# A change to a kernel

A Trainium2 kernel in raw Bass. Each change is traced through the code before it is run; then its result is given, and at the end why.

## The inputs

From the reference program:

~~~python
D_MODEL = 1024
BATCH = 1
SEQ = 256
DEPTH = 2
CTX_LEN = 256
GRID_W = 64
DIFF_HEADS = 4
DIFF_HD = 64
DIFF_VD = 2 * DIFF_HD
MLA_HEADS = 8
MLA_NOPE = 64
MLA_ROPE = 32
MLA_VD = 64
MLA_Q_RANK = 384
MLA_KV_RANK = 256
FOURIER_GROUPS = 4
FOURIER_GROUP_DIM = 128
N_BRANCHES = 3
D_FF = 2816
Q_BLOCK = 128
ROPE_BASE = 10000.0
RMS_EPS = 1e-6
N_MOD = 9
DIFF_Q_W = DIFF_HEADS * 2 * DIFF_HD
DIFF_V_W = DIFF_HEADS * DIFF_VD
FOURIER_W = FOURIER_GROUPS * FOURIER_GROUP_DIM
MLA_OUT_W = MLA_HEADS * MLA_VD
IN_SIZES = (DIFF_Q_W, DIFF_Q_W, DIFF_V_W, MLA_Q_RANK, MLA_KV_RANK, MLA_ROPE, FOURIER_W, N_BRANCHES * D_MODEL)
IN_WIDTH = sum(IN_SIZES)
kernel_name = 'hybrid_diff_mla_fourier_macaron_dit'
_drawn_inputs = setup_inputs
def setup_inputs(seed: int = 0) -> dict:
    key = jax.random.key(seed)
    ks = jax.random.split(key, 24)
    def nrm(k, shape, s):
        return jax.random.normal(k, shape, jnp.float32) * s
    def gain(k, shape):
        return 1.0 + 0.02 * jax.random.normal(k, shape, jnp.float32)
    return {
        'x': nrm(ks[0], (BATCH, SEQ, D_MODEL), 1.0),
        'c': nrm(ks[1], (BATCH, D_MODEL), 1.0),
        'ctx': nrm(ks[2], (BATCH, CTX_LEN, D_MODEL), 1.0),
        'c_ctx': nrm(ks[3], (D_MODEL,), 1.0),
        'ada_w': nrm(ks[4], (DEPTH, D_MODEL, N_MOD * D_MODEL), 0.5 * D_MODEL ** -0.5),
        'ada_b': nrm(ks[5], (DEPTH, N_MOD * D_MODEL), 0.02),
        'norm_g': gain(ks[6], (DEPTH, 3, D_MODEL)),
        'ffn_w_in': nrm(ks[7], (DEPTH, 2, D_MODEL, 2 * D_FF), D_MODEL ** -0.5),
        'ffn_w_out': nrm(ks[8], (DEPTH, 2, D_FF, D_MODEL), D_FF ** -0.5),
        'w_in': nrm(ks[9], (DEPTH, D_MODEL, IN_WIDTH), D_MODEL ** -0.5),
        'diff_lambda': nrm(ks[10], (DEPTH, 4, DIFF_HD), 0.1),
        'diff_subln_g': gain(ks[11], (DEPTH, DIFF_VD)),
        'mla_q_norm_g': gain(ks[12], (DEPTH, MLA_Q_RANK)),
        'mla_w_uq': nrm(ks[13], (DEPTH, MLA_Q_RANK, MLA_HEADS * (MLA_NOPE + MLA_ROPE)), MLA_Q_RANK ** -0.5),
        'mla_kv_norm_g': gain(ks[14], (DEPTH, MLA_KV_RANK)),
        'mla_w_ukv': nrm(ks[15], (DEPTH, MLA_KV_RANK, MLA_HEADS * (MLA_NOPE + MLA_VD)), MLA_KV_RANK ** -0.5),
        'w_branch_diff': nrm(ks[16], (DEPTH, DIFF_V_W, D_MODEL), DIFF_V_W ** -0.5),
        'w_branch_mla': nrm(ks[17], (DEPTH, MLA_OUT_W, D_MODEL), MLA_OUT_W ** -0.5),
        'w_branch_fourier': nrm(ks[18], (DEPTH, FOURIER_W, D_MODEL), FOURIER_W ** -0.5),
        'w_out': nrm(ks[19], (DEPTH, D_MODEL, D_MODEL), D_MODEL ** -0.5),
        'final_norm_g': gain(ks[20], (D_MODEL,)),
    }
def setup_inputs(seed=0):
    import zlib
    import numpy as np
    out = dict(_drawn_inputs(seed))
    spreads = {}
    factors = {'norm_g': 6.937,
     'diff_lambda': 8.0,
     'diff_subln_g': 8.0,
     'mla_q_norm_g': 8.0,
     'mla_w_uq': 2.765,
     'mla_kv_norm_g': 8.0,
     'final_norm_g': 2.957}
    for name, (base, spread) in spreads.items():
        noise = np.random.default_rng([zlib.crc32(name.encode()), seed]).standard_normal(out[name].shape)
        drawn = base * np.exp(spread * noise) if base else spread * noise
        out[name] = __import__('jax').numpy.asarray(drawn.astype(out[name].dtype))
    for name, factor in factors.items():
        out[name] = (out[name] * factor).astype(out[name].dtype)
    return out
~~~

## The kernel

This version passes the check below. Parts that the changes do not touch are left out, as marked.

~~~python
import math
from contextlib import ExitStack, nullcontext
import concourse.bass as bass
from concourse import mybir
import numpy as np
F32 = mybir.dt.float32
F32R = mybir.dt.float32r
ACT = mybir.ActivationFunctionType
ALU = mybir.AluOpType
AX_X = mybir.AxisListType.X
ds = bass.ds
P = 128
D_MODEL, SEQ, CTX_LEN, DEPTH, GRID_W = 1024, 256, 256, 2, 64
TOK = CTX_LEN + SEQ
DC = D_MODEL // P
# ... lines 16 to 18 left out
DIFF_HEADS, DIFF_HD = 4, 64
# ... lines 20 to 22 left out
QC, KVC = Q_RANK // P, KV_RANK // P
FG = 4
NB = 3
# ... lines 26 to 29 left out
RAW = 2
H = 1024
F_HALVES = [12, 10]
HALF = SEQ // 2 + 1
MODT = N_MOD * DC
ADA_JOBS = DEPTH * MODT // 4
ADA_FIRST = 4
# ... lines 37 to 43 stand in the diff
FREE_NX = 4
ROPES = [("q", 0), ("k", 0), ("q", 1), ("k", 1), ("q", 2), ("q", 3), ("k", 2), ("k", 3)]
A_Q23, A_K23, A_V, A_L, A_F, A_KVV = 2, 3, 4, 6, 9, 12
A_UK = [[11, *range(14, 21)], [11, 14, 15, 17, 19, 21, 23, 25]]
A_GATE = [16, 18, 20, 22, 24, 26, 27, 28]
EARLY = 2 * len(A_GATE)
# ... lines 50 to 56 left out
def unit_plan():
# ... lines 58 to 61 left out
    def add(kind, n, w, counted=1):
# ... lines 63 to 67 left out
    def ffn(l, k):
        for part, nf in enumerate(F_HALVES):
            first = 0
            if part == 0:
# ... lines 72 to 74 left out
                first = 2
# ... lines 76 to 85 left out
        for kind, n, w in (("proj", 8, (1024, 1024)), ("kr", 1, (1024, 1024)), ("proj", 2, (1024, 1024)),
                           ("uk", 1, (QC * P, KVC * P)), ("kvv", 2, (256, 256))):
# ... lines 88 to 107 left out
SLOTS = UP_SLOTS + DC + F_HALVES[1]
def ada_vs(a):
    return (0,) if a >= ADA_LATENT else (0, 1)
def ada_plan():
    slots, number, ends = {}, {}, {}
    for ffn, jobs in ADA_RANGES.items():
        ops = [(a, kc, v) for a in jobs for kc in range(DC) for v in ada_vs(a)]
        first = [-(-s * len(ops) // SLOTS) for s in range(SLOTS + 1)]
        slots[ffn] = [ops[first[s]:first[s + 1]] for s in range(SLOTS)] + [[]] * DC
        for s in range(SLOTS):
            for op in slots[ffn][s]:
                number[op] = len(number) + 1
# ... lines 120 to 125 stand in the diff
def build(nc, A):
    M = MARKS
    with ExitStack() as ctx:
        def sb(name, shape, dt=F32):
            return ctx.enter_context(nc.sbuf_tensor(name, shape, dt))
        def sem(name):
            return ctx.enter_context(nc.semaphore(name))
# ... lines 133 to 135 left out
        raw = sb("w_raw", [P, RAW, 2, H])
        wh = sb("w_hi", [P, 2, 2, H], F32R)
        wl = sb("w_lo", [P, 2, 2, H], F32R)
        R = sb("split_scratch", [P, 13312], F32R)
        S = sb("scratch", [P, 8192])
# ... lines 141 to 143 left out
        cz = sb("c_columns", [P, DC, 32])
        turned_sum = sb("ada_turned_sum", [P, 2, 4])
        ident = sb("ident", [P, P])
        mean = sb("mean_weights", [P, len(MEANS), 2])
        mean_x = sb("mean_weights_x", [P, 14])
# ... lines 149 to 155 stand in the diff
        gsub = sb("gain_sub", [P, DEPTH])
        gq = sb("gain_q", [P, DEPTH * QC])
        gkv = sb("gain_kv", [P, DEPTH * KVC])
        vec = sb("vectors", [P, DC, 2])
        amul = sb("norm_scale", [P, 2, DC])
# ... lines 161 to 170 left out
        ps = ctx.enter_context(nc.psum_tensor("ps", [P, 8, 512], F32))
        B_RB2, B_ADA, B_ST, B_RB = 4, 5, 6, 7
        B_TR, B_O, B_S = 6, 7, 2
# ... lines 174 to 177 left out
        def v(ap, pat, **k):
            return ap.rearrange(pat, **k)
# ... lines 180 to 186 left out
        X = x[:].rearrange("p c n -> p (c n)")
        T = {("q", 0): 0, ("q", 1): 512, ("k", 0): 1024, ("k", 1): 1536,
             ("q", 2): 2048, ("q", 3): 2560, ("k", 2): 3072, ("k", 3): 3584}
        T = {k: X[:, a:a + 512] for k, a in T.items()}
# ... lines 191 to 212 left out
        MK = v(R[:, 4096:6144], "p (b z n) -> p b z n", b=2, z=2)
        MQ = v(R[:, 6144:8192], "p (b z n) -> p b z n", b=2, z=2)
        YFh, YFl = (v(R[:, a:a + 2048], "p (c n) -> p c n", c=4) for a in (4096, 6144))
        YMh, YMl = (v(R[:, a:a + 2048], "p (c n) -> p c n", c=4) for a in (8192, 10240))
        MG = v(S[:, 4096:8192], "p (m n) -> p m n", m=DC)
        sig = v(SA[:, 0:1024], "p (b n) -> p b n", b=2)
        prod = v(SA[:, 1024:2048], "p (b n) -> p b n", b=2)
        out_y = v(SC, "p (m n) -> p m n", m=DC)
        uh, ul = (v(R[:, a:a + DC * (SEQ + 2)], "p (c n) -> p c n", c=DC) for a in (1024, 7168))
        plain_x, plain_y = (lambda c, k=k: nx[:, k + c % 2, (LAT, CTX)[c // 2 % 2]] for k in (0, 2))
# ... lines 223 to 228 stand in the diff
        scale_ready = sem("scale_ready")
        lam_ready = sem("lam_ready")
        lam_exp = sem("lam_exp")
        first_sq_ready = sem("first_sq_ready")
        first_sum_ready = sem("first_sum_ready")
        consts_loaded = sem("consts_loaded")
        tables_loaded = sem("tables_loaded")
        out_stored = sem("out_stored")
        hi_ready = sem("hi_ready")
        split_ready = sem("split_ready")
        half_used = sem("half_used")
# ... lines 240 to 271 left out
        sig_ready = sem("sig_ready")
        merge_ready = sem("merge_ready")
        x_saved = sem("x_saved")
# ... lines 275 to 281 stand in the diff
        csq_ready = sem("csq_ready")
        cacc_ready = sem("cacc_ready")
        osq_ready = sem("osq_ready")
# ... lines 285 to 287 left out
        plain_hi = sem("plain_hi")
        plain_ready = sem("plain_ready")
# ... lines 290 to 296 stand in the diff
        khi_ready = sem("khi_ready")
        qhi_ready = sem("qhi_ready")
# ... lines 299 to 329 left out
        sel = ada_rows[:, 0:P]
# ... lines 331 to 344 left out
        def evac(l, name):
            return len(EVACS) * l + EVACS.index(name) + 1
# ... lines 347 to 358 left out
        def is_plain(l, k):
            return (l, k) == (DEPTH - 1, 2)
        def up_units(l, k, part, planned=True):
            m = M[("up", l, k, part)]
            plain = PLAIN - 2 if is_plain(l, 2 * k) and part == 0 and not planned else 0
# ... lines 364 to 373 left out
        def head_at(l, t):
            per = len(item_list(l, 1)[0])
# ... lines 376 to 379 left out
        def gate_at(l, t):
            n = t - 1
            return (att(l, A_GATE[n // 2]), n % 2, n) if l == DEPTH - 1 and 0 <= n < EARLY else None
        def merge_pieces(l):
            m = M[("merge", l)]
            if l < DEPTH - 1:
# ... lines 386 to 391 stand in the diff
        def _(sp):
            at = {k: 0 for k in KINDS}
            W = (1024, 1024)
# ... lines 395 to 418 stand in the diff
                    sp.wait_ge(ada_done, n - 3 if n < 7 else 3)
                elif n == 6:
                    sp.wait_ge(stat_done, 1)
                sp.dma_start(dst, A["ada"][n]).then_inc(loaded, 16)
            sp.dma_start(vec[:], A["vec"]).then_inc(c_loaded, 16)
            for k in range(2):
                half = slice(4 * k, 4 * k + 4)
                sp.dma_start(x[:, half, :], A["x"][:, half, :]).then_inc(x_loaded[k], 16)
            load_ada(0)
            load_ada(1)
            load_units(0, [("up", W)] * 2)
# ... lines 430 to 441 stand in the diff
                for part, nf in enumerate(F_HALVES):
                    units = up_units(l, k, part)
                    load_units(units[0][0], [("up", W)] * len(units))
                    load_units(M[("down", l, k, part)]["u"], [(f"dn{part}", (nf * 64,) * 2)] * DC)
            for l in range(DEPTH):
# ... lines 447 to 449 left out
                sp.wait_ge(psum_free, FREE + M[("pre", l, 1)]["q"])
                kept = slice(0, TOK) if l < DEPTH - 1 else LAT
                sp.dma_start(saved[:, :, kept], x[:, :, kept]).then_inc(x_saved, 16)
                load_range(att(l, A_V), att(l, A_UK[0][4]))
                sp.wait_ge(ylo_ready, FREE_NX + chunks_before(l) + QC + KVC)
                sp.dma_start(DFT_D, A["dft"][:, 0:256]).then_inc(tables_loaded, 16)
                sp.wait_ge(ydlo_ready, DIFF_HEADS * (l + 1))
                sp.dma_start(SD[:, 1024:2048], A["dft"][:, 256:1280]).then_inc(tables_loaded, 16)
                ahead = M[("merge", l)]["u"] + (6 if l < DEPTH - 1 else EARLY // 2 + 2)
                load_range(att(l, A_UK[0][4]), ahead)
# ... lines 460 to 471 stand in the diff
                sp.wait_ge(out_ready, k + 1)
                sp.dma_start(A["out"][:, half, :], out_y[:, half, :]).then_inc(out_stored, 16)
            sp.wait_ge(out_stored, 32)
        @block.tensor
        def _(pe):
            done = dict(norm=0, group=0, chunk=0, item=0, pair=0, head=0, four=0, weights=0)
            def half(u, h, i=0, per=0):
                pe.wait_ge(split_ready, 2 * u + h + 1 + i * (2 * per))
            def pair_free(q, i=0, per=0):
                pe.wait_ge(psum_free, FREE + q - 1 + i * per)
# ... lines 482 to 508 left out
            def ada_sums(a):
# ... lines 510 to 513 left out
                nc.tensor.matmul(ps[:, B_ADA, 0:32], sel, folded[:, a % 2, :], start=True, stop=True).then_inc(rows_done, 1)
# ... lines 515 to 680 left out
            def ffn(l, k):
                both = l < DEPTH - 1 or k == 0
                cols = width(both)
                slot = 0
# ... lines 685 to 723 left out
            def piece(l, name, part=0, parts=1):
# ... lines 725 to 727 left out
                if name in BANK_BEFORE and part == 0:
                    pe.wait_ge(evacuated, evac(l, BANK_BEFORE[name]))
# ... lines 730 to 747 left out
            def tokens(u, b, k, hi, lo, part=0, parts=1):
# ... lines 749 to 751 left out
                for t in (2 * b, 2 * b + 1) if parts == 1 else (2 * b + part,):
                    rows = slice(t * P, (t + 1) * P)
                    out = ps[:, b, (t % 2) * 256:(t % 2) * 256 + 256]
                    for h in range(2):
                        for kk in range(k // 2):
# ... lines 757 to 760 left out
                            ins = nc.tensor.matmul(out, hi[:, c, rows], wl[:, u % 2, h, w], start=False, stop=False)
                            ins = nc.tensor.matmul(out, lo[:, c, rows], wh[:, u % 2, h, w],
                                                   start=False, stop=(c == k - 1))
                if part == parts - 1:
                    if b == 0:
# ... lines 766 to 778 stand in the diff
                    ins = nc.tensor.transpose(ps[:, B_TR, kc * P:(kc + 1) * P], src[:, kc * P:(kc + 1) * P], ident[:])
                ins.then_inc(tr_done, 1)
            def outputs(a, g, nk, rows, vcols):
# ... lines 782 to 787 left out
            def diff_attention(l):
                items, pairs = item_list(l, DIFF_HEADS)
                a0, g0 = done["item"], done["pair"]
                def scores(t):
# ... lines 792 to 797 left out
                    if t < 2:
                        pe.wait_ge(evacuated, evac(l, "q23.1" if t else "k01.1"))
                    q_hi, q_lo = Qh[:, h, col:col + P], Ql[:, h, col:col + P]
                    k_hi, k_lo = Kh[:, h, 0:nk], Kl[:, h, 0:nk]
                    for n, (q_, k_) in enumerate(((q_hi, k_hi), (q_lo, k_hi), (q_hi, k_lo))):
                        for m in range(2):
                            rows = slice(64 * m, 64 * m + 64)
                            ins = nc.tensor.matmul(ps[:, b + m, 0:nk], q_[rows], k_[rows],
                                                   start=(n == 0), stop=(n == 2), tile_position=(64 * m, 0))
# ... lines 807 to 819 stand in the diff
                    if t >= 3 and items[t - 3][2] == 1:
                        h, g, _, _, nk = items[t - 3]
                        pe.wait_ge(evacuated, evac(l, f"v{h // 2}.1"))
                        outputs(a0 + t - 3, g0 + g, nk, slice(0, P), slice(h * P, (h + 1) * P))
# ... lines 824 to 856 left out
            def mla_head(l, i):
# ... lines 858 to 862 left out
                for h, cols, k, hi, lo in ((0, width(l < DEPTH - 1), QC, CNh, CNl), (1, slice(0, TOK), KVC, CKh, CKl)):
                    if i == 1:
                        pe.wait_ge(evacuated, evac(l, f"kvv1.{h}"))
# ... lines 866 to 872 left out
            def mla_attention(l):
# ... lines 874 to 915 left out
                if l == DEPTH - 1:
                    pe.wait_ge(gate_taken, EARLY)
# ... lines 918 to 955 left out
            for l in range(DEPTH):
# ... lines 957 to 960 left out
                    norm_and_pair(l, 0)
                ffn(l, 0)
# ... lines 963 to 976 stand in the diff
                mla_attention(l)
                fourier(l)
                m = M[("merge", l)]
# ... lines 980 to 1025 left out
        def _(act):
            done = dict(norm=0, nt=0, y=0, item=0, pair=0, four=0, chain=0)
            def link(ins):
                done["chain"] += 1
                ins.then_inc(act_chain, 1)
                act.wait_ge(act_chain, done["chain"])
            def round_half(u, h, i=0, per=0, n=1):
                if u + i * per >= len(UNITS):
# ... lines 1034 to 1045 stand in the diff
            def used(u, h, i=0, per=0):
                act.wait_ge(half_used, 2 * u + h + 1 + i * (2 * per))
            def load_quarter(q):
                act.dma_start(*ada_quarter(q)).then_inc(quarter_loaded[q % 4], 16)
            def ada_loads(ffn, slot):
                for a, kc, v_ in ADA_OPS[ffn][slot - 1] if ffn in ADA_OPS and slot else ():
                    q = 4 * (a - ADA_FIRST) + kc // 2
                    if kc % 2 and v_ == ada_vs(a)[-1] and q + 4 < 4 * (ADA_JOBS - ADA_FIRST):
                        act.wait_ge(ada_added, ADA_NO[a, kc, v_])
                        load_quarter(q + 4)
            def ada_stage(a):
                act.wait_ge(ada_turned, a)
                act.wait_ge(ada_done, 2 * a + 2)
                nc.scalar.copy(ada_rows[:], ps[:, B_ADA, :]).then_inc(ada_staged, 1)
# ... lines 1060 to 1072 left out
            def x_norm(l, k):
# ... lines 1074 to 1076 left out
                act.wait_ge(half_used, 2 * M[("pre", l, k)]["u"])
# ... lines 1078 to 1121 left out
            def hidden(u, q, f, fl, cols):
# ... lines 1123 to 1129 left out
                nc.scalar.copy(hh[:, fl, cols], ht[:, b, cols]).then_inc(hhi_ready, 1)
            def plain_norm(l, k):
# ... lines 1132 to 1136 left out
                def rounded(j):
                    act.wait_ge(psum_free, FREE + m["q"] + j + 1)
                    nc.scalar.copy(hh[:, j, LAT], ht[:, (m["f"] + j) % 2, LAT]).then_inc(hhi_ready, 1)
# ... lines 1140 to 1145 left out
                def chunk_hi(c):
                    nc.scalar.copy(xnh[:, c, LAT], plain_y(c)).then_inc(yhi_ready, 1)
# ... lines 1148 to 1175 left out
            def ffn(l, k):
                both = l < DEPTH - 1 or k == 0
                cols = width(both)
                pre = M[("pre", l, 2 * k)]
                for j in range(0 if is_plain(l, 2 * k) else 2):
                    hidden(pre["u"] + j, pre["q"] + j, pre["f"] + j, j, cols)
                if (l, k) == (0, 0):
                    act.wait_ge(ada_turned, ADA_FIRST)
                    act.dma_start(sel, A["sel"]).then_inc(sel_loaded, 16)
                slot = 0
# ... lines 1186 to 1192 left out
            def tile(t, c):
                return t[:, c, :] if isinstance(c, int) else t[:, ds(c, 1), :].rearrange("p a n -> p (a n)")
            def final_gain(c):
                nc.scalar.activation(out_y[:, c, :], x[:, c, LAT], ACT.Copy, scale=gfin[:, c:c + 1]).then_inc(gain_ready, 1)
            def down(m, cols, final, ffn=None, slot=0, plain=False):
# ... lines 1198 to 1206 left out
                for first, n in ([(0, 1), (4, 1)] if end else [(0, DC // 4)]):
                    for i in range(n):
                        for j in range(first, first + 4):
# ... lines 1210 to 1214 left out
                            late = plain and c == DC - 1
# ... lines 1216 to 1222 left out
                            if plain:
                                nc.scalar.activation(uh[:, c, 0:SEQ], x[:, c, LAT], ACT.Copy,
                                                     scale=amul[:, S_X, c:c + 1]).then_inc(plain_hi, 1)
                            if late:
# ... lines 1227 to 1233 stand in the diff
                before, pre = M[("wout", l)] if k == 2 else M[("down", l - 1 + k, 1 - k, 1)], M[("pre", l, k)]
                n, u, q, d = norm_after(before), pre["u"], pre["q"], before["d"]
                t0 = l * MODT + 3 * k * DC
# ... lines 1237 to 1243 left out
                def scaled(cols, s_, c):
# ... lines 1245 to 1252 left out
                    nc.scalar.copy(xnh[:, c, cols], nx[:, 2 + c % 2, cols]).then_inc(yhi_ready, 1)
# ... lines 1254 to 1281 left out
            def copy_transposed(a, g, t, nk):
# ... lines 1283 to 1285 left out
                nc.scalar.copy(WT[:, g % 2, 0:nk // P, t * P:(t + 1) * P],
                               ps[:, B_TR, 0:nk].rearrange("p (k n) -> p k n", n=P)).then_inc(wt_ready, 1)
            def take(l, name, dst, cols, bank, scale=1.0):
                kind, h = name.split(".")
                used(att(l, {"q01": 0, "k01": 1, "q23": A_Q23, "k23": A_K23, "F0": A_F, "F1": A_F + 1}[kind]), int(h))
                nc.scalar.activation(dst, ps[:, bank, cols], ACT.Copy, scale=scale).then_inc(evacuated, 1)
# ... lines 1292 to 1296 left out
            def take_values(l, name):
                n, b = int(name[-3]), int(name[-1])
                u, first = (att(l, A_V + n), 4 * l + n) if name[0] == "v" else (att(l, A_KVV + n), 4 * l + 2 + n)
                if b == 0:
                    act.wait_ge(tokens_done, first + 1)
                else:
                    used(u, 1)
                nc.scalar.copy(Vt[:, 2 * b:2 * b + 2, 256 * n:256 * n + 256],
                               ps[:, b, :].rearrange("p (t n) -> p t n", t=2)).then_inc(evacuated, 1)
            def round_qk(l, n):
                kind, h = ROPES[n]
                act.wait_ge(rot_used, len(ROPES) * l + n + 1)
                cols = slice(0, TOK) if kind == "k" else width(l < DEPTH - 1)
                nc.scalar.copy((Qh if kind == "q" else Kh)[:, h, cols], T[kind, h][:, cols]).then_inc(qhi_ready, 1)
            def latent(l, name):
# ... lines 1312 to 1320 left out
                nc.scalar.copy(CQ[:, n, cols], ps[:, h, cols]).then_inc(evacuated, 1)
# ... lines 1322 to 1348 left out
            def between(l):
# ... lines 1350 to 1353 left out
                def hi(dst, src, c):
                    act.wait_ge(y_ready, done["y"] + 1)
                    nc.scalar.copy(dst[:, c], src[:, c]).then_inc(yhi_ready, 1)
# ... lines 1357 to 1435 left out
            for l in range(DEPTH):
# ... lines 1437 to 1468 left out
                for c in range(4):
                    act.wait_ge(turned_back, 4 * l + c + 1)
                    nc.scalar.copy(YMh[:, c, cols], ps[:, B_Y[c], cols]).then_inc(ymhi_ready, 1)
# ... lines 1472 to 1474 left out
                for t in range(len(jobs) + 2):
# ... lines 1476 to 1481 left out
                    if 1 <= t <= len(jobs):
# ... lines 1483 to 1485 left out
                        nc.scalar.copy(Sin[:, (t - 1) % 2, 0:HALF], ps[:, 6 + (t - 1) % 2, 0:HALF]).then_inc(sin_taken, 1)
                    if t >= 2:
                        g, sc_ = jobs[t - 2]
                        act.wait_ge(yf_summed, k0 + t - 1)
                        nc.scalar.copy(YFh[:, g, sc_], Yf[:, (t - 2) % 3, :]).then_inc(yf_hi, 1)
                done["four"] += len(jobs)
                m = M[("merge", l)]
                def early_sigmoid(n):
                    act.wait_ge(gate_taken, EARLY)
# ... lines 1495 to 1510 left out
                act.wait_ge(half_used, 2 * M[("wout", l)]["u"] - 1)
                for c in range(DC):
# ... lines 1513 to 1515 left out
                    nc.scalar.copy(xnh[:, c, cols], MG[:, c, cols]).then_inc(yhi_ready, 1)
# ... lines 1517 to 1522 left out
        def _(pool):
            done = dict(norm=0, chunk=0, chain=0)
            def link(ins):
                done["chain"] += 1
                ins.then_inc(pool_chain, 1)
                pool.wait_ge(pool_chain, done["chain"])
# ... lines 1529 to 1588 left out
        def _(dve):
            done = dict(norm=0, group=0, chunk=0, item=0, pair=0, qhi=0, four=0, chain=0, y=0, nt=0)
            def link(ins):
                done["chain"] += 1
                ins.then_inc(dve_chain, 1)
                dve.wait_ge(dve_chain, done["chain"])
            def split_half(u, h, i=0, per=0, n=1):
                if u + i * per >= len(UNITS):
# ... lines 1597 to 1603 stand in the diff
                    split_half(u, h, i, per, n)
            def used(u, h, i=0, per=0):
                dve.wait_ge(half_used, 2 * u + h + 1 + i * (2 * per))
            def tile(t, c):
                return t[:, c, :] if isinstance(c, int) else t[:, ds(c, 1), :].rearrange("p a n -> p (a n)")
# ... lines 1609 to 1625 left out
            def ada_ops(ffn, slot):
                for a, kc, v_ in ADA_OPS[ffn][slot] if ffn in ADA_OPS else ():
# ... lines 1628 to 1636 left out
                    else:
                        dve.wait_ge(ada_added, ADA_NO[a, kc - 1, v_])
# ... lines 1639 to 1665 left out
            def x_norm(l, k):
# ... lines 1667 to 1671 left out
                def by_rstd(c):
                    nc.vector.tensor_tensor(nx[:, c % 2, cols], x[:, c, cols], row, ALU.mult).then_inc(nt_ready, 1)
# ... lines 1674 to 1697 left out
            def first_scale(p):
# ... lines 1699 to 1701 left out
                for s_ in range(2):
                    link(nc.vector.tensor_scalar(amul[:, s_, t], mods[:, s_, DC + 2 * p:DC + 2 * p + 2], 1.0, None, ALU.add))
                    nc.vector.tensor_tensor(amul[:, s_, t], amul[:, s_, t], gains[:, t], ALU.mult).then_inc(scale_ready, 1)
                dve.wait_ge(scale_ready, 2 * p + 2)
            def first_norm_and_pair():
# ... lines 1707 to 1717 left out
                def by_rstd(c):
                    if c >= 2:
                        dve.wait_ge(yhi_ready, c - 1)
                    nc.vector.tensor_tensor(nx[:, c % 2, :], x[:, c, :], row, ALU.mult).then_inc(nt_ready, 1)
# ... lines 1722 to 1750 left out
                    low(2 * p + 1)
                for n in ("nt", "y", "chunk"):
                    done[n] += DC
# ... lines 1754 to 1760 stand in the diff
                    link(nc.vector.tensor_tensor(lamt[:, l], lam4[:, l, :, 0], lam4[:, l, :, 1], ALU.mult))
                nc.vector.tensor_reduce(lamp[:], lamt, axis=AX_X, op=ALU.add).then_inc(lam_ready, 1)
            def lambdas():
# ... lines 1764 to 1768 left out
            def final_norm():
# ... lines 1770 to 1773 left out
                for k in range(2):
                    half = out_y[:, 4 * k:4 * k + 4, :]
                    nc.vector.tensor_tensor(half, half, row.unsqueeze(1).to_broadcast([P, 4, SEQ]), ALU.mult).then_inc(out_ready, 1)
# ... lines 1777 to 1782 left out
            def plain_low(c, cols):
                dve.wait_ge(plain_hi, c + 2)
                nc.vector.scalar_tensor_tensor(out=ul[:, c, cols], in0=x[:, c, LAT], scalar=amul[:, S_X, c:c + 1],
                                               in1=uh[:, c, cols].bitcast(F32), op0=ALU.mult, op1=ALU.subtract
                                               ).then_inc(plain_ready, 1)
            def plain_norm(l, k):
# ... lines 1789 to 1794 left out
                def rows(j):
# ... lines 1796 to 1798 left out
                    nc.vector.tensor_copy(shifted[:, 2 * j:2 * j + 2], ps[:, bank:bank + 2, SEQ]).then_inc(rows_applied, 1)
                    nc.vector.tensor_tensor(sil[:, b, LAT], ps[:, bank, 0:SEQ], token_row, ALU.mult).then_inc(rows_applied, 1)
                    nc.vector.tensor_tensor(ht[:, b, LAT], ps[:, bank + 1, 0:SEQ], token_row, ALU.mult).then_inc(rows_applied, 1)
                def gated(j):
# ... lines 1803 to 1805 left out
                    nc.vector.scalar_tensor_tensor(out=ht[:, b, LAT], in0=ht[:, b, LAT], scalar=shifted[:, 2 * j + 1:2 * j + 2],
                                                   in1=sil[:, b, LAT], op0=ALU.add, op1=ALU.mult).then_inc(psum_free, 1)
# ... lines 1808 to 1811 left out
                def by_rstd(c):
                    if c >= 4:
                        dve.wait_ge(y_ready, done["y"] + c - 3)
                    nc.vector.tensor_tensor(plain_x(c), x[:, c, LAT], token_row, ALU.mult).then_inc(nt_ready, 1)
                def scaled(c):
                    dve.wait_ge(nt_ready, done["nt"] + c + 1)
                    dve.wait_ge(low_ready, c - 3)
                    nc.vector.tensor_scalar(plain_y(c), plain_x(c), amul[:, S_X, c:c + 1],
                                            mods[:, S_X, t0 + c:t0 + c + 1], ALU.mult, ALU.add).then_inc(scaled_ready, 1)
# ... lines 1821 to 1847 left out
            def down(m, both, ffn=None, slot=0, back=None, plain=False):
                dve.wait_ge(psum_free, FREE + m["q"])
                if plain:
                    t0 = (DEPTH - 1) * MODT + 6 * DC
                    dve.wait_ge(plain_hi, 1)
                    nc.vector.tensor_tensor(ul[:, :, SEQ:SEQ + 2], mods[:, S_X, t0:t0 + DC].unsqueeze(2).to_broadcast([P, DC, 2]),
                                            uh[:, :, SEQ:SEQ + 2].bitcast(F32), ALU.subtract).then_inc(plain_ready, 1)
                if back is not None:
                    dve.wait_ge(x_back, back)
                end = m["u"] + DC >= len(UNITS)
                for first, n in ([(0, 1), (4, 1)] if end else [(0, DC // 4)]):
                    for i in range(n):
                        for j in range(first, first + 4):
# ... lines 1861 to 1864 left out
                            late = plain and c == DC - 1
# ... lines 1866 to 1870 left out
                            for st, s_ in streams(both):
                                g = ghalf[:, s_, c:c + 1] if isinstance(c, int) else ghalf[:, s_, ds(c, 1)]
                                xt = tile(x, c)[:, st]
# ... lines 1874 to 1884 stand in the diff
                before, pre = M[("wout", l)] if k == 2 else M[("down", l - 1 + k, 1 - k, 1)], M[("pre", l, k)]
                n, u = norm_after(before), pre["u"]
# ... lines 1887 to 1896 left out
                def by_rstd(cols, c):
                    row = ps[:, (B_RB, B_RB2)[done["group"] % 2], cols]
                    nc.vector.tensor_tensor(nx[:, c % 2, cols], x[:, c, cols], row, ALU.mult).then_inc(nt_ready, 1)
# ... lines 1900 to 1951 left out
            def ffn(l, k):
                both = l < DEPTH - 1 or k == 0
                cols = width(both)
                pre = M[("pre", l, 2 * k)]
                for j in range(0 if is_plain(l, 2 * k) else 2):
                    hidden(pre["u"] + j, pre["q"] + j, pre["f"] + j, j, cols)
                slot = 0
                for part, nf in enumerate(F_HALVES):
# ... lines 1960 to 1965 left out
                    elif k == 0 or l + 1 < DEPTH:
                        norm_scale(*((l, 1) if k == 0 else (l + 1, 0)))
                    down(M[("down", l, k, part)], both, (l, k), slot)
                    slot += DC
# ... lines 1970 to 1977 stand in the diff
                kind, h = ROPES[n]
                hi, lo = (Qh, Ql) if kind == "q" else (Kh, Kl)
                cols = slice(0, TOK) if kind == "k" else width(l < DEPTH - 1)
# ... lines 1981 to 1986 left out
            def negmax(a, banks, nk):
                dve.wait_ge(qk_done, a + 1)
                n = len(banks)
                src = ps[:, banks[0], 0:nk] if n == 1 else ps[:, banks[0]:banks[0] + 2, 0:nk]
# ... lines 1991 to 2001 left out
            def take_output(g, dst, rows):
                dve.wait_ge(pv_done, g + 1)
                nc.vector.tensor_copy(dst, ps[rows, B_O, 0:256]).then_inc(o_ready, 1)
# ... lines 2005 to 2031 left out
            def between(l):
                cols, all_ = width(l < DEPTH - 1), slice(0, TOK)
                nt = (cols.stop - cols.start) // P
                def scale(chunk, gain, c, bank):
                    nc.vector.scalar_tensor_tensor(out=chunk[:, c], in0=chunk[:, c], scalar=gain, in1=ps[:, bank, c],
                                                   op0=ALU.mult, op1=ALU.mult).then_inc(y_ready, 1)
# ... lines 2038 to 2141 left out
            for l in range(DEPTH):
# ... lines 2143 to 2205 left out
                for u, q, h, j in merge_pieces(l):
# ... lines 2207 to 2212 left out
                    else:
# ... lines 2214 to 2219 left out
                        dve.wait_ge(sig_ready, m["g"] + j + 1 - (0 if both else EARLY))
# ... lines 2221 to 2223 left out
                    dst = MG[:, j // NB, cols]
# ... lines 2225 to 2231 left out
                    if b:
# ... lines 2233 to 2235 left out
                        nc.vector.tensor_tensor(dst, dst, prod[:, b - 1, cols], ALU.add).then_inc(merge_ready, 1)
# ... lines 2237 to 2246 left out
    return nc
def _rows(w):
    return w.reshape(-1, P, w.shape[-1]).transpose(1, 0, 2)
# ... lines 2250 to 2255 stand in the diff
        nf = dim // 4
        freqs = np.power(np.float32(ROPE_BASE), -np.arange(nf, dtype=np.float32) / nf)
        t = np.arange(SEQ)
        ar = (t // GRID_W).astype(np.float32)[:, None] * freqs
# ... lines 2260 to 2275 stand in the diff
    rope_m[MLA_QD:] = rope(MLA_ROPE)[:, 1] * sign[:, None]
    k, n = np.arange(P), np.arange(SEQ)
    ang_d = 2 * np.pi * (np.outer(k, k) % P) / P
    ang_n = 2 * np.pi * (np.outer(n, n) % SEQ) / SEQ
# ... lines 2280 to 2286 stand in the diff
    def put(kind, *halves):
        out[kind].append(np.concatenate([h.reshape(P, -1) for h in halves], 1))
    for l in range(DEPTH):
# ... lines 2290 to 2343 left out
def kernel(**inputs):
# ... lines 2345 to 2347 left out
    I = {k: _np.asarray(v_) for k, v_ in inputs.items()}
# ... lines 2349 to 2360 left out
    A = {k[3:]: nc.dram_tensor(k, v_.shape, F32, kind="ExternalInput").ap() for k, v_ in arrays.items()}
    A["out"] = nc.dram_tensor("out", (P, DC, SEQ), F32, kind="ExternalOutput").ap()
# ... lines 2363 to 2366 left out
~~~

## The check

Each version is built for the chip and then run in the instruction-level simulator with its race detector on. The run must end, and the outputs must be finite and agree with the reference within bounds. A version can fail by a data race, a semaphore race, a deadlock, NaN or inf, wrong values, a read of memory that it has not written, or a refusal by the build. The simulator fills memory that was never written with NaN and refuses most reads of bytes that still belong to an earlier tile.

## Change 1, to the kernel above

~~~diff
--- before.py
+++ after.py
@@ -37,7 +37,7 @@
 FIRST_PAIRS = 4
 SPLIT = [(0, 1), (0, 2), (1, 0), (1, 1)]
 ADA_W = 2048
-PLAIN = 3
+PLAIN = 4
 CTX, LAT = slice(0, CTX_LEN), slice(CTX_LEN, TOK)
 S_X, S_C = 0, 1
 FREE = 2
@@ -120,6 +120,8 @@
                 ends[op[0]] = s
     return slots, number, ends
 MARKS, UNITS = unit_plan()
+NARROW = {MARKS[name, DEPTH - 1]["u"] + j: j for name, n in (("merge", EARLY // 2), ("wout", DC)) for j in range(n)}
+UPPER = [u for u in sorted(NARROW) if NARROW[u] // 2 % 2]
 ADA_OPS, ADA_NO, ADA_END = ada_plan()
 MEANS = [2 * DIFF_HD, Q_RANK, KV_RANK]
 KINDS = ["up", "dn0", "dn1", "proj", "kr", "kvv", "uk", "gate", "br", "merge", "wout"]
@@ -149,7 +151,6 @@
         ada_rows = sb("ada_rows", [P, 512])
         rope_d = sb("rope_d", [P, 2, SEQ])
         rope_m = sb("rope_m", [P, SEQ])
-        ROT_D = sb("rot_d", [P, P])
         rope_t = sb("rope_tmp", [P, SEQ])
         gains = sb("gains", [P, DEPTH * 3 * DC])
         gfin = sb("gain_final", [P, DC])
@@ -223,6 +224,7 @@
         token_row, shifted = aw[:, 0, 0:SEQ], aw[:, 1, 0:2 * PLAIN]
         early_gates = v(aw[:].rearrange("p a n -> p (a n)"), "p (j n) -> p j n", j=EARLY)
         raw_loaded = [sem(f"raw_loaded{k}") for k in range(RAW)]
+        upper_loaded = [sem(f"upper_loaded{k}") for k in range(RAW)]
         c_loaded = sem("c_loaded")
         bias_loaded = sem("bias_loaded")
         x_loaded = [sem(f"x_loaded{k}") for k in range(2)]
@@ -275,7 +277,6 @@
         x_back = sem("x_back")
         evacuated = sem("evacuated")
         tokens_done = sem("tokens_done")
-        rot_done = sem("rot_done")
         rot_used = sem("rot_used")
         kr_ready = sem("kr_ready")
         krhi_ready = sem("krhi_ready")
@@ -290,7 +291,6 @@
         rows_applied = sem("rows_applied")
         scaled_ready = sem("scaled_ready")
         low_ready = sem("low_ready")
-        ahead_loaded = sem("ahead_loaded")
         early_ready = sem("early_ready")
         ymhi_ready = sem("ymhi_ready")
         ymlo_ready = sem("ymlo_ready")
@@ -386,6 +386,13 @@
                 return [(m["u"] + j, m["q"] + j, None, j) for j in range(DC * NB)]
             return ([(m["u"] + j // 2, m["q"] + j // 2, j % 2, j) for j in range(EARLY)]
                     + [(m["u"] + j - EARLY // 2, m["q"] + j - EARLY // 2, None, j) for j in range(EARLY, DC * NB)])
+        def raw_first(u):
+            return H // 2 if u in UPPER else 0
+        def raw_landed(u):
+            upper = [v_ for v_ in UPPER if v_ <= u and v_ % RAW == u % RAW]
+            if u in UPPER:
+                return upper_loaded[u % RAW], 16 * len(upper)
+            return raw_loaded[u % RAW], 16 * (u // RAW + 1 - len(upper))
         def step_at(l, t, step):
             return head_at(l, t - HEAD_STEPS[step][l])
         @block.sync
@@ -395,24 +402,20 @@
             def load_units(u0, body):
                 for j, (kind, w) in enumerate(body):
                     u, slot = u0 + j, (u0 + j) % RAW
-                    if u >= RAW:
+                    if NARROW.get(u, 0) >= 2:
+                        sp.wait_ge(split_ready, 2 * (u - 2 * RAW) + 2)
+                    elif u >= RAW:
                         sp.wait_ge(split_ready, 2 * (u - RAW) + 2)
                     src = A[kind][at[kind]]
                     at[kind] += 1
-                    if 0 <= u - M[("pre", DEPTH - 1, 2)]["u"] < 2:
-                        dst, src = raw[:, slot, :, 0:H // 2], src.rearrange("p (h n) -> p h n", h=2)[:, :, 0:H // 2]
-                    elif w[0] == w[1]:
-                        dst = raw[:, slot, :, 0:w[0]]
+                    if w[0] == w[1]:
+                        dst = raw[:, slot, :, raw_first(u):raw_first(u) + w[0]]
                         src = src.rearrange("p (h n) -> p h n", h=2)
                     else:
                         dst = raw[:, slot].rearrange("p h n -> p (h n)")[:, 0:w[0] + w[1]]
-                    sp.dma_start(dst, src).then_inc(raw_loaded[slot], 16)
+                    sp.dma_start(dst, src).then_inc(raw_landed(u)[0], 16)
             def load_range(u0, u1):
                 load_units(u0, [(kind, (QC * P,) * 2 if kind == "uk" else w) for kind, w in UNITS[u0:u1]])
-            def load_ahead(l, j):
-                if is_plain(l, 2):
-                    src = A["up"][at["up"] + j].rearrange("p (h n) -> p h n", h=2)
-                    sp.dma_start(raw[:, (M[("pre", l, 2)]["u"] + j) % RAW, :, H // 2:H], src[:, :, H // 2:H]).then_inc(ahead_loaded, 16)
             def load_ada(n):
                 dst, loaded, _ = ada_home(n)
                 if n in (4, 5, 7):
@@ -430,12 +433,21 @@
             for n in range(2, 2 * ADA_FIRST):
                 load_ada(n)
             for dst, src in ((gfin[:], A["final_g"]), (gsub[:], A["sub_g"]), (gq[:], A["q_g"]),
-                             (gkv[:], A["kv_g"]), (ROT_D[:], A["rot_d"]), (rope_d[:], A["rope_d"]), (rope_m[:], A["rope_m"])):
+                             (gkv[:], A["kv_g"]), (rope_d[:], A["rope_d"]), (rope_m[:], A["rope_m"])):
                 sp.dma_start(dst, src).then_inc(consts_loaded, 16)
             sp.wait_ge(ada_done, 2 * ADA_FIRST - 1)
             sp.dma_start(SB[:, 1536:2048], A["lam"]).then_inc(consts_loaded, 16)
             def load_pair(l, k, kind):
-                load_units(M[("pre", l, k)]["u"], [(kind, W)] * 2)
+                if not is_plain(l, k):
+                    load_units(M[("pre", l, k)]["u"], [(kind, W)] * 2)
+                    return
+                for cols, back, landed in ((slice(0, H // 2), 2 * RAW, raw_loaded), (slice(H // 2, H), RAW, upper_loaded)):
+                    for j in range(2):
+                        u = M[("pre", l, k)]["u"] + j
+                        sp.wait_ge(split_ready, 2 * (u - back) + 2)
+                        src = A[kind][at[kind] + j].rearrange("p (h n) -> p h n", h=2)
+                        sp.dma_start(raw[:, u % RAW, :, cols], src[:, :, cols]).then_inc(landed[u % RAW], 16)
+                at[kind] += 2
             def load_ffn(l, k):
                 if (l, k) != (0, 0):
                     load_pair(l, 2 * k, "up")
@@ -460,12 +472,7 @@
                 sp.wait_ge(ymlo_ready, 4 * (l + 1))
                 sp.wait_ge(ab_done, fourier_jobs(l))
                 sp.dma_start(x[:, :, kept], saved[:, :, kept]).then_inc(x_back, 16)
-                w = M[("wout", l)]["u"]
-                load_range(ahead, w + 3)
-                load_ahead(l, 0)
-                load_range(w + 3, w + 5)
-                load_ahead(l, 1)
-                load_range(w + 5, w + DC)
+                load_range(ahead, M[("wout", l)]["u"] + DC)
                 load_ffn(l, 1)
             for k in range(2):
                 half = slice(4 * k, 4 * k + 4)
@@ -766,13 +773,6 @@
                         ins.then_inc(tokens_done, 1)
                     else:
                         ins.then_inc(half_used, 2)
-            def rotate(l, n):
-                kind, h = ROPES[n]
-                pe.wait_ge(evacuated, evac(l, f"{kind}{'01' if h < 2 else '23'}.{h % 2}"))
-                if n >= 2:
-                    pe.wait_ge(rot_used, len(ROPES) * l + n - 1)
-                nc.tensor.matmul(ps[:, (B_TR, B_O)[n % 2], 0:SEQ], ROT_D[:], T[kind, h][:, LAT], start=True, stop=True
-                                 ).then_inc(rot_done, 1)
             def transposes(a, nk, src):
                 pe.wait_ge(wt_ready, a)
                 for kc in range(nk // P):
@@ -807,13 +807,9 @@
                     ins.then_inc(qk_done, 1)
                 scores(0)
                 piece(l, "v0.0")
-                rotate(l, 6)
-                rotate(l, 7)
                 for t in range(len(items) + 3):
                     if t + 1 < len(items):
                         scores(t + 1)
-                    if t == 2:
-                        pe.wait_ge(rot_used, len(ROPES) * (l + 1))
                     if 0 <= t - 2 < len(items):
                         pe.wait_ge(w_ready, done["weights"] + t - 1)
                         transposes(a0 + t - 2, items[t - 2][4], Pd[:, t % 2, 0])
@@ -963,14 +959,8 @@
                 norm_and_pair(l, 1)
                 pe.wait_ge(mods_ready, ADA_RANGES[l, 0][-1] + 1)
                 piece(l, "q23.0")
-                rotate(l, 0)
-                rotate(l, 1)
                 piece(l, "q23.1")
-                rotate(l, 2)
-                rotate(l, 3)
                 piece(l, "k23.0")
-                rotate(l, 4)
-                rotate(l, 5)
                 piece(l, "k23.1")
                 diff_attention(l)
                 between(l)
@@ -1034,12 +1024,12 @@
                     return
                 w = UNITS[u + i * per][1][h]
                 if h == 0:
-                    act.wait_ge(raw_loaded[u % RAW], 16 * (u // RAW + 1) + i * (16 * per // RAW))
+                    act.wait_ge(*raw_landed(u + i * per))
                     if 0 <= u - M[("pre", DEPTH - 1, 2)]["u"] < 2:
-                        act.wait_ge(ahead_loaded, 16 * (u - M[("pre", DEPTH - 1, 2)]["u"] + 1))
+                        act.wait_ge(upper_loaded[u % RAW], 16 * (1 + sum(v_ % RAW == u % RAW for v_ in UPPER)))
                 if 2 * u + h >= 4:
                     act.wait_ge(half_used, 2 * u + h - 3 + i * (2 * per))
-                nc.scalar.copy(wh[:, u % 2, h, 0:w], raw[:, u % RAW, h, 0:w]).then_inc(hi_ready, 1)
+                nc.scalar.copy(wh[:, u % 2, h, 0:w], raw[:, u % RAW, h, raw_first(u + i * per):raw_first(u + i * per) + w]).then_inc(hi_ready, 1)
             def round_unit(u, i=0, per=0, n=1):
                 for h in range(2):
                     round_half(u, h, i, per, n)
@@ -1227,7 +1217,7 @@
                                 round_unit(u + 2, i, 4, n)
                             if end:
                                 if j == 0:
-                                    act.wait_ge(consts_loaded, 16 * 8)
+                                    act.wait_ge(consts_loaded, 16 * 7)
                                 if j < DC - 1:
                                     final_gain(j)
             def split_norm_and_pair(l, k):
@@ -1597,7 +1587,7 @@
                     return
                 w = UNITS[u + i * per][1][h]
                 dve.wait_ge(hi_ready, 2 * u + h + 1 + i * (2 * per))
-                nc.vector.tensor_tensor(wl[:, u % 2, h, 0:w], raw[:, u % RAW, h, 0:w],
+                nc.vector.tensor_tensor(wl[:, u % 2, h, 0:w], raw[:, u % RAW, h, raw_first(u + i * per):raw_first(u + i * per) + w],
                                         wh[:, u % 2, h, 0:w].bitcast(F32), ALU.subtract).then_inc(split_ready, 1)
             def split_unit(u, i=0, per=0, n=1):
                 for h in range(2):
@@ -1754,7 +1744,7 @@
                 done["group"] += 1
                 dve.drain().then_inc(rb_used, 1)
             def lambda_parts():
-                dve.wait_ge(consts_loaded, 16 * 8)
+                dve.wait_ge(consts_loaded, 16 * 7)
                 lam4 = SB[:, 1536:2048].rearrange("p (l a b d) -> p l a b d", l=DEPTH, a=2, b=2)
                 lamt = rope_t[:].rearrange("p (l a d) -> p l a d", l=DEPTH, a=2)
                 for l in range(DEPTH):
@@ -1874,11 +1864,12 @@
                                 ins = nc.vector.scalar_tensor_tensor(out=xt, in0=ps[:, 2 * (q % 2), st], scalar=g,
                                                                      in1=xt, op0=ALU.mult, op1=ALU.add)
                             ins.then_inc(psum_free, 1)
-                            if plain:
+                            if late:
                                 plain_low(c, slice(0, SEQ))
-                            if late:
                                 split_half(u + 2, 0, i, 4, n)
                             split_half(u + 2, 1, i, 4, n)
+                            if plain and not late:
+                                plain_low(c, slice(0, SEQ))
                             if ffn in ADA_OPS:
                                 ada_ops(ffn, slot + c)
             def split_norm_and_pair(l, k):
@@ -1970,8 +1961,9 @@
             def rope(l, n):
                 kind, h = ROPES[n]
                 src, tmp = T[kind, h][:, LAT], Of[:, 3, 256 * (n % 2):256 * (n % 2) + 256]
-                dve.wait_ge(rot_done, len(ROPES) * l + n + 1)
-                nc.vector.tensor_tensor(tmp, ps[:, (B_TR, B_O)[n % 2], 0:SEQ], rope_d[:, 1, :], ALU.mult)
+                dve.wait_ge(evacuated, evac(l, f"{kind}{'01' if h < 2 else '23'}.{h % 2}"))
+                link(nc.vector.stream_shuffle(tmp, src, SWAPPED))
+                nc.vector.tensor_tensor(tmp, tmp, rope_d[:, 1, :], ALU.mult)
                 link(nc.vector.tensor_tensor(src, src, rope_d[:, 0, :], ALU.mult))
                 nc.vector.tensor_tensor(src, src, tmp, ALU.add).then_inc(rot_used, 1)
             def low_qk(l, n):
@@ -2250,6 +2242,7 @@
 def _cols(v_):
     return np.ascontiguousarray(v_.reshape(-1, P).T)
 ROTATED = np.arange(MLA_ROPE).reshape(2, 2, -1)[:, ::-1].reshape(-1)
+SWAPPED = [p ^ DIFF_HD // 4 for p in range(32)]
 HEAD_COLS = np.concatenate([np.arange(MLA_QD), MLA_NOPE + ROTATED])
 def _tables():
     def rope(dim):
@@ -2260,16 +2253,9 @@
         ac = (t % GRID_W).astype(np.float32)[:, None] * freqs
         ang = np.concatenate([ar, ar, ac, ac], -1).T
         return np.stack([np.cos(ang), np.sin(ang)], 1).astype(np.float32)
-    def rotation(n, dim, first):
-        r, q = np.zeros((n, n), np.float32), dim // 4
-        for base in range(first, n, dim):
-            for m in range(dim):
-                if (m // q) % 2 == 0:
-                    r[base + m + q, base + m] = -1.0
-                else:
-                    r[base + m - q, base + m] = 1.0
-        return r
     rope_d = np.concatenate([rope(DIFF_HD)] * 2)
+    quarter = np.arange(P) // (DIFF_HD // 4) % 2
+    rope_d[:, 1] *= np.where(quarter == 0, -1, 1).astype(np.float32)[:, None]
     rope_m = np.zeros((P, SEQ), np.float32)
     rope_m[MLA_NOPE:MLA_QD] = rope(MLA_ROPE)[:, 0]
     sign = np.where(np.arange(MLA_ROPE) // (MLA_ROPE // 4) % 2 == 0, -1, 1).astype(np.float32)
@@ -2280,7 +2266,7 @@
     s = (SEQ * P) ** -0.5
     cn, sn = (f(ang_n).reshape(2, P, SEQ).transpose(1, 0, 2).reshape(P, 2 * SEQ) for f in (np.cos, np.sin))
     dft = np.concatenate([np.cos(ang_d) * s, np.sin(ang_d) * s, cn, -sn], 1).astype(np.float32)
-    return dict(rope_d=rope_d, rope_m=rope_m, rot_d=rotation(P, DIFF_HD, 0), sel=np.tile(np.eye(32, dtype=np.float32), (4, 4)),
+    return dict(rope_d=rope_d, rope_m=rope_m, sel=np.tile(np.eye(32, dtype=np.float32), (4, 4)),
                 dft=dft)
 def _pack(I):
     out = {k: [] for k in KINDS + ["ada"]}
~~~

### Trace

**1. Hunks in order.**
- `PLAIN` goes from 3 to 4, so `shifted` becomes `aw[:, 1, 0:8]`.
- `NARROW` and `UPPER` mark the last layer's first 8 merge units and its 8 wout units. Those with j = 2, 3, 6, 7 go to columns 512:1024 of their raw slot.
- `rot_d` leaves SBUF and the tables. The consts DMAs drop from 8 to 7.
- `upper_loaded[2]` is added; `rot_done` and `ahead_loaded` go.
- `raw_first` and `raw_landed` give offset, semaphore and count.
- SP: `load_units` waits four units back for j ≥ 2. `load_pair` splits the plain pair into two lower and two upper DMAs. `load_ahead` goes.
- PE: `rotate` and its waits go.
- ACT and DVE: raw reads are offset by `raw_first(u + i * per)`. The consts waits become 16*7.
- DVE: `plain_low` moves after the splits except for the last chunk, and `rope` uses `stream_shuffle` with `SWAPPED`. The host folds a sign into `rope_d`.

**2. Consts count.** The list now holds gfin, gsub, gq, gkv, rope_d and rope_m, which is 6, and lam makes 7. Both waits read `16 * 7`, so they ask for every DMA. Closed.

**3. Rope arithmetic.** The old matrix gave out[m] = -src[m+16] for even quarters and +src[m-16] for odd ones (q = 64//4 = 16). `SWAPPED` is p ^ 16 within each 32 partitions, the same partner. `quarter == 0` gives -1 on the sine rows, so the values agree. The shuffle is a Vector operation within 32 partitions, SBUF to SBUF.

Is it ordered? `link(stream_shuffle)` waits before `tmp` is multiplied and before `src` is overwritten. The multiply of `tmp` has no increment of its own, but the linked multiply behind it completes later on the in-order engine, before the add. `src` is guarded by `evacuated` at the same evac index PE used to wait for. The removed PE wait on `rot_used` protected B_TR and B_O, which rope no longer reads. Where `Of` lies is left out, so an earlier first use of it cannot be checked.

**4. Narrow slots, data.** Let u0 be the first merge unit, even for the example.
- j=0 goes to slot 0 lower after split of u0-2.
- j=2 goes to slot 0 upper after `2 * (u - 4) + 2`, again split of u0-2, the last full-width tenant.
- j=4 goes lower after split of j=0; j=6 goes upper after split of j=2.
- Unit u0+8 waits for split of u0+6, which follows u0+4.

For wout, j=2 waits for unit w-2, the last tenant of the upper columns it takes. No overwrite is early.

**5. Narrow slots, semaphores.** For j=0 the lower count is u//2+1 less the upper units so far. j=2 increments `upper_loaded[0]`, so j=0 and j=2 in flight together do not share a semaphore. j=4 issues only after j=0 was split, hence landed. Each wait can be met by its own DMA only. This holds up.

**6. The plain pair, loads.** With w the first wout unit, the pair follows at w+8 and w+9, since `load_range` ends at w+DC and `load_ffn` follows. SP issues:
- lower of w+8 after split of w+4, into `raw_loaded[0]`;
- lower of w+9 after split of w+5, into `raw_loaded[1]`;
- upper of w+8 after split of w+6, into `upper_loaded[0]`;
- upper of w+9 after split of w+7, into `upper_loaded[1]`.

The destinations are free in each case. The upper DMAs are issued last.

**7. The plain pair, reads.** Who waits for `upper_loaded` before ACT copies `raw[:, slot, 0, 0:1024]`? The wait stands under `if 0 <= u - M[("pre", DEPTH - 1, 2)]["u"] < 2`, where `u` is the unshifted argument. The neighbouring line was changed to `raw_landed(u + i * per)`.

The caller is `round_unit(u + 2, i, 4, n)` in `down`. For wout of the last layer `end` is false (on DVE it is `m["u"] + DC >= len(UNITS)`, and the final-gain code hangs on it), so the loop is first=0, n=2, i = 0, 1 and j = 0..3. The line that sets `u` is left out, but passing `i, 4` only names the right unit if u = w + j, because the callee adds i*4.
- First trip, j=0, i=0: unit w+2.
- Trip j=0, i=1: u+2 = w+2, shifted to w+6, which is in `UPPER` and correctly handled.
- Trip j=2, i=1: u+2 = w+4, shifted to w+8, the first plain unit. The test is 0 <= (w+4) - (w+8) = -4, which is false.
- Trip j=3, i=1: w+5 shifted to w+9, again -4, false.

So on these trips the `upper_loaded` wait is not emitted.

**8. Does another wait order the upper half?** ACT waits for `raw_landed(w+8)`, the lower DMA only. It also waits for `half_used` up to 2*(w+4)+0-3+8 = 2*(w+6)+1, meaning PE used half 0 of w+6. That puts the read close to the moment when SP, waiting for split of w+6, issues the upper DMA. It says nothing of that DMA's landing, and the Trainium skill's DMA page puts a transfer's fixed cost near 2 µs and takes only the full completion count as proof of landing.

In the version before, the upper pieces were issued ahead of the lower ones on the same queue, over the same 128 partitions. The same page has each engine's increment land after its earlier writes, so the lower count could cover them. Now the order is reversed, and that cover is gone. The ACT read of columns 512:1024, and the DVE read in `split_half` behind it, race with the upper DMA's write. Stale bytes there would be w+6's weights.

**9. Remaining places.** Moving `plain_low` behind the splits: DVE waits for `hi_ready` and then `plain_hi >= c + 2`, both produced by ACT without waiting for this `plain_low` in the printed lines. No cycle is visible. For `PLAIN = 4`, `up_units` skips two units and `shifted` takes 8 columns. The bank choice in `rows(j)` is left out and cannot be judged.

**10. Weighing.** The rope change, the counts and the narrow slots close. The upper half of the plain pair does not: its guard tests the unshifted `u` while the units are reached with i=1. The doubt is the left-out line that sets `u` in `down`; if it delivered w+8 directly, the guard would fire and the version would probably pass. On the printed calls, a data race between the upper DMA and ACT's copy is expected first, ahead of any wrong values.

Verdict before the run: it fails with a data race (chance of passing: 40 in 100).

### Result

The version failed with a data race.

~~~text
RaceCondition: Single-core race (core 0)
READ(w_raw) without proper synchronization with prior op WRITE(w_raw) that updates upper_loaded0 to 80, but this READ only waited on upper_loaded0 >= 64. The prior op is SDMA packets on HWDGE queue of SP (qSPDynamicHW) engines 0,1,2,3,4,5,6,7,8,9,10,11,12,13,14,15 (#248 on engine 0).
Prior Instruction I-536 :  SP DMACopy wait:S[split_ready]>=438 out=[dt.float32@w_raw_set+512:[[4096, 128], [1024, 2], [1, 512]]] in=[dt.float32@in_up_set+17302016:[[1024, 256], [1, 1], [1, 512]]] queue=qSPDynamicHW mode=Copy oob_is_err=True cce_op=AluOpType.bypass single_packet=False ant_dge_precooked=False  update:S[upper_loaded0]+=16
Current Instruction I-17295 : ACT TensorCopy wait:S[half_used]>=437 out=[dt.float32r@w_hi_set:[[4096, 128], [1, 1024]]] in=[dt.float32@w_raw_set:[[4096, 128], [1, 1024]]]  update:S[hi_ready]++1
~~~

## Trying a fix

Step 7 of the trace found this: the guard tests unshifted `u`. `upper_loaded0` reaches 80 = 16*5 with the first plain unit's upper DMA; its four `UPPER` predecessors give 64. The SP wait of 438 and ACT's `half_used>=437` put w at 212, so this is unit 220.

~~~diff
--- before.py
+++ after.py
@@ -1026,5 +1026,5 @@
                 if h == 0:
                     act.wait_ge(*raw_landed(u + i * per))
-                    if 0 <= u - M[("pre", DEPTH - 1, 2)]["u"] < 2:
+                    if 0 <= u + i * per - M[("pre", DEPTH - 1, 2)]["u"] < 2:
                         act.wait_ge(upper_loaded[u % RAW], 16 * (1 + sum(v_ % RAW == u % RAW for v_ in UPPER)))
                 if 2 * u + h >= 4:
~~~

The guard now fires for units w+8 and w+9, asking for 16*(1+4) = 80 on the right slot, since `per` = 4 keeps the parity. The DVE read follows through `hi_ready`. No deadlock is visible: the upper DMAs need only the splits of w+6 and w+7, which ACT rounds earlier. The run got past the rope change without a race, but `PLAIN = 4` and the moved `plain_low` still act behind this point in partly unprinted code. Passing is likely. Chance of passing: 80 in 100.

The patched version failed with a data race.

~~~text
RaceCondition: Single-core race (core 0)
WRITE(split_scratch) without proper synchronization with prior op READ(split_scratch) which is PE instruction #10224, but this WRITE is only synchronized with PE instructions through #10198.
Prior Instruction I-12476 :  PE Matmult out=[dt.float32@ps_set+1536:[[4096, 128], [1, 258]]] in=[dt.float32r@split_scratch_set+1024:[[13312, 128], [1, 258]], dt.float32r@w_lo_set+3072:[[4096, 128], [1, 128]]] start_tensor_calc=False stop_tensor_calc=False tile_size=(128, 128) tile_position=(0, 0) 
Current Instruction I-17367 : ACT TensorCopy wait:S[psum_free]>=175 out=[dt.float32r@split_scratch_set+1280:[[13312, 128], [1, 256]]] in=[dt.float32@scratch_set+5376:[[8192, 128], [1, 256]]]  update:S[hhi_ready]++1
~~~

### A second try, on top of the first

The first fault is gone; another that it hid now shows. ACT writes `split_scratch` columns 1280:1536, waiting on `psum_free>=175`. This fits `rounded(2)`: `hh` likely starts at column 0, so tile 2's latent half begins at 1024 + 256. `uh` starts at 1024 with 258 columns a chunk, so chunks 0 and 1 overlap it. The prior PE read is chunk 0 with `w_lo` at 3072, half 1 of an odd unit, into bank 3: plain pair 3, unit 223. A half takes 24 matmuls, so #10224 is the second of its half 1 after #10198. With `PLAIN` at 3, pair 2 was the last reader, and its `psum_free` covered the write. `PLAIN = 4` added a later reader. With `uh` left at 1024, the repair must hold tiles from 2 on until PE finishes pair 3; `half_used` counts exactly that, without needing a further DVE step.

~~~diff
--- before.py
+++ after.py
@@ -1127,4 +1127,6 @@
                 def rounded(j):
                     act.wait_ge(psum_free, FREE + m["q"] + j + 1)
+                    if j >= 2:
+                        act.wait_ge(half_used, 2 * (M[("pre", DEPTH - 1, 2)]["u"] + PLAIN))
                     nc.scalar.copy(hh[:, j, LAT], ht[:, (m["f"] + j) % 2, LAT]).then_inc(hhi_ready, 1)
                 def scaled(c):
~~~

The wait asks for 2*(220+4) = 448, both halves of unit 223, so every PE read of `uh` and `ul` precedes the write. DVE's low part follows through `hhi_ready`. A deadlock is unlikely: #10224 ran before this write, so ACT had rounded and DVE had split half 1 of unit 223, and the bank was free. The remaining risk is a third fault in the unprinted rest of the plain norm, or wrong values. Passing is somewhat more likely than not. Chance of passing: 74 in 100.

The patched version passed the check.

The pass confirms that waiting for `half_used` at 448 lets the version run race-free with correct values; it was not run on a chip. The patch cures the fault, and gives up the overlap of rounding tile 2 with pair 3's matmuls. For tile 3 the added wait likely repeats what `psum_free` gives. The place of `hh`, the 24 matmuls per half and the step from #10224 to pair 3 rest on left-out lines. The low parts' order through `hhi_ready` was inferred, not shown.

## Why change 1 failed

The rule for the first fault comes from the code: the two column halves of each unit of the plain pair that `load_pair` loads arrive by separate DMAs, so ACT needs the full count of both, unless the one it waits for was issued after the other on the same queue and runs on the same engines. Before the change `ahead_loaded` had the same unshifted test. There the upper halves were issued ahead of later loads that ACT did wait for, and the strongly ordered increments of the Trainium skill's DMA page covered them.

The second rule: a tile laid over columns that PE still reads must wait for the last reader. `uh` and `ul` keep the fixed bases 1024 and 7168 while `PLAIN` sets how many pairs read them. Before the change the last reader came one pair earlier, and the `psum_free` wait of `rounded` likely covered it.

A chip could be harmed too. In the first fault no wait of ACT covers the landing of unit 220's upper DMA, so ACT may read unit 218's old weights. In the second, nothing kept ACT from overwriting activations that pair 3 had still to read.

The trace in hindsight. The forecast was right on the first race. Steps 7 and 8 decided it: the unshifted test, then the absence of any other wait.

One number is false. Step 7 says of w+9 "again -4"; the test subtracts the first plain unit, so (w+5) - (w+8) = -3. The condition is still false.

Step 7's `u` = w + j rested on a left-out line, as step 10 said; the message settles it for the unit of slot 0.

The trace named no second fault, and the second run shows one. Step 9's list of what `PLAIN = 4` changes passed over `uh, ul`, whose bases stay fixed while one more pair reads them. Step 10's closing choice, the guard or a probable pass, therefore missed it: with the guard mended the version still failed.

Steps 3 and 9 left `Of` and `rows(j)` open. The patched version passed with both as they are, so no further fault showed there, though their lines remain unseen.

To carry over. When a load is split over two semaphores or issued in a new order, recompute every guard with the loop's shifted unit index; here a neighbouring line used `u + i * per` and the guard did not. Check also whether issue order had been covering a wait that was never emitted. When a count such as `PLAIN` grows, look again at every buffer with a fixed base that the added work reads, and at the waits that named the old last reader.
